# A change to a kernel

A Trainium2 kernel in Tile for eight cores. Each change is traced through the code before it is run; then its result is given, and at the end why.

## The inputs

From the reference program:

~~~python
D_MODEL = 1024
BATCH = 1
SEQ = 512
DEPTH = 1
D_PLE = 256
M_HEADS = 4
M_QK = 128
M_V = 256
M_WIDTH = M_HEADS * M_V
M_CHUNK = 64
CONV_W = 4
A_HEADS = 8
A_DH = 64
A_WIDTH = A_HEADS * A_DH
IDX_HEADS = 8
IDX_DH = 64
TOPK_MAX = 256
Q_BLOCK = 128
REL_BUCKETS = 32
REL_MAX_DIST = 128
D_MIX = M_WIDTH + A_WIDTH
EPS = 1e-6
PROJ_SIZES = [
    M_HEADS * M_QK,
    M_HEADS * M_QK,
    M_WIDTH,
    M_WIDTH,
    M_WIDTH,
    2 * M_HEADS,
    A_WIDTH,
    A_WIDTH,
    A_WIDTH,
    A_WIDTH,
    IDX_HEADS * IDX_DH,
    IDX_DH,
    IDX_HEADS,
]
PROJ_TOTAL = int(sum(PROJ_SIZES))
SPLIT_POINTS = [int(v) for v in np.cumsum(PROJ_SIZES)[:-1]]
kernel_name = "hybrid_mlstm_dsa_parallel_heads"
_drawn_inputs = setup_float32
def setup_float32(seed: int = 0) -> dict:
    key = jax.random.key(0)
    ks = jax.random.split(key, 16)
    f32 = jnp.float32
    x = jax.random.normal(ks[0], (BATCH, SEQ, D_MODEL), f32)
    p = jax.random.normal(ks[1], (DEPTH, BATCH, SEQ, D_PLE), f32)
    w_in = jax.random.normal(ks[2], (DEPTH, D_MODEL, PROJ_TOTAL), f32) * D_MODEL ** -0.5
    i_bias = 0.1 * jax.random.normal(ks[3], (DEPTH, M_HEADS), f32)
    f_bias = jnp.linspace(3.0, 6.0, M_HEADS, dtype=f32)[None] + 0.1 * jax.random.normal(ks[4], (DEPTH, M_HEADS), f32)
    b_gate = jnp.concatenate([i_bias, f_bias], axis=-1)
    conv_w = jax.random.normal(ks[5], (DEPTH, CONV_W, 2 * M_HEADS * M_QK), f32) * CONV_W ** -0.5
    w_out = jax.random.normal(ks[6], (DEPTH, D_MIX, D_MODEL), f32) * D_MIX ** -0.5
    norm_in = 1.0 + 0.1 * jax.random.normal(ks[7], (DEPTH, D_MODEL), f32)
    m_norm = 1.0 + 0.1 * jax.random.normal(ks[8], (DEPTH, M_WIDTH), f32)
    rel_bias = 0.5 * jax.random.normal(ks[9], (REL_BUCKETS, A_HEADS), f32)
    w_ple = jax.random.normal(ks[10], (DEPTH, D_PLE, D_MODEL), f32) * D_PLE ** -0.5
    w_ple_gate = jax.random.normal(ks[11], (DEPTH, D_MODEL, D_MODEL), f32) * D_MODEL ** -0.5
    norm_final = 1.0 + 0.1 * jax.random.normal(ks[12], (D_MODEL,), f32)
    return {"x": x, "p": p, "w_in": w_in, "b_gate": b_gate, "conv_w": conv_w, "w_out": w_out,
            "norm_in": norm_in, "m_norm": m_norm, "rel_bias": rel_bias, "w_ple": w_ple,
            "w_ple_gate": w_ple_gate, "norm_final": norm_final}
def setup_float32(seed=0):
    import zlib
    import numpy as np
    out = dict(_drawn_inputs(seed))
    spreads = {}
    factors = {}
    for name, (base, spread) in spreads.items():
        noise = np.random.default_rng([zlib.crc32(name.encode()), seed]).standard_normal(out[name].shape)
        drawn = base * np.exp(spread * noise) if base else spread * noise
        out[name] = __import__('jax').numpy.asarray(drawn.astype(out[name].dtype))
    for name, factor in factors.items():
        out[name] = (out[name] * factor).astype(out[name].dtype)
    return out
def setup_inputs():
    return {k: jnp.asarray(v).astype(jnp.bfloat16) for k, v in setup_float32(0).items()}
~~~

## The kernel

This version passes the check below.

~~~python
import math
import numpy as np
from concourse import mybir
import concourse.bass as bass
from concourse.libnrt import PhysicalAddress, logical_to_physical_core_id
from concourse.replica_groups import get_cc_xor_peer_info
f32 = mybir.dt.float32
bf = mybir.dt.bfloat16
ALU = mybir.AluOpType
AF = mybir.ActivationFunctionType
AX = mybir.AxisListType
ET = mybir.EngineType
CORES = ("core_a", "core_b", "hbm")
EPS = 1e-6
BIG = 1e30
GRP = [list(range(8))]
def input_shard_spec():
    return {"p": (None, None, CORES, None), "x": (None, CORES, None), "m_norm": (None, CORES)}
def _bf16(a):
    import ml_dtypes
    return np.ascontiguousarray(a.astype(ml_dtypes.bfloat16))
def _constants():
    p = np.arange(128)
    rowsel = np.zeros((12, 4, 128))
    for i in range(4):
        for part in range(3):
            rowsel[part * 4 + i, i, :] = 1.0
    dist = np.maximum(511 - np.arange(1024), 0)
    lg = np.log(np.maximum(dist, 1).astype(np.float32) / np.float32(16))
    large = 16 + (lg / np.float32(math.log(8.0)) * np.float32(16)).astype(np.int32)
    bucket = np.where(dist < 16, dist, np.minimum(large, 31))
    onehot = (np.arange(32)[:, None] == bucket[None, 320:576]).astype(np.float64)
    onehot[31, :] -= 1.0
    half = p // 64
    t = p % 64
    mask = np.zeros((8, 128, 256))
    for c in range(8):
        s = half[:, None] * 256 + np.arange(256)[None, :]
        mask[c] = np.where(s <= (c * 64 + t)[:, None], 0.0, -BIG)
    return _bf16(onehot), _bf16(mask), _bf16(rowsel.reshape(12, 512))
def kernel(tc, ins, outs):
    nc = tc.nc
    V, S, G, T = nc.vector, nc.scalar, nc.gpsimd, nc.tensor
    oh_np, mask_np, rs_np = _constants()
    oh_d = nc.inline_tensor(oh_np, name="k_oh")
    mask_d = nc.inline_tensor(mask_np, name="k_mask")
    rs_d = nc.inline_tensor(rs_np, name="k_rs")
    win = ins["w_in"][0]
    x_d = ins["x"][0]
    with tc.sbuf_pool(name="sb", bufs=1) as sb, \
            tc.sbuf_pool(name="wk", bufs=2) as wk, \
            tc.psum_pool(name="ps", bufs=4) as ps, \
            tc.tile_pool(name="dr", bufs=1, space=bass.MemoryType.DRAM) as drp:
        def mm_tile(shape, dt=f32, name="mm"):
            return ps.tile(shape, dt, name=name, tag="mm", bufs=3)
        def ms_tile(shape, dt=f32, name="ms"):
            return ps.tile(shape, dt, name=name, tag="ms", bufs=1)
        def lg_tile(shape, dt=f32, name="lg"):
            return ps.tile(shape, dt, name=name, tag="lg", bufs=4)
        def st(shape, name, dt=bf):
            return sb.tile(shape, dt, name=name)
        def dma(out, in_):
            return nc.sync.dma_start(out=out, in_=in_)
        def wload(tile_ap, off, n, k0=0, k1=8):
            return dma(tile_ap, win[128 * k0:128 * k1, bass.ds(off, n)].rearrange("(k p) n -> p k n", p=128))
        ikr = st([128, 8, 64], "ikr")
        uT = st([128, 8, 512], "uT")
        uTv = uT[:].rearrange("p k (r t) -> p k r t", r=8)
        qr = st([128, 8, 64], "qr")
        kr = st([128, 9, 512], "kr")
        vr = st([128, 8, 4, 64], "vr")
        azr = st([128, 8, 64], "azr")
        hr = st([128, 8, 2, 64], "hr")
        mxr = st([1, 8, 64], "mxr")
        g8r = st([128, 9, 8], "g8r", f32)
        qkx = st([128, 2, 512], "qkx")
        evs = [st([128, 8, 256], "ev%d" % f) for f in range(2)]
        wrm = st([128, 512], "wrm")
        V.memset(wrm[:], 0.0)
        ones_b = st([128, 128], "ones_b")
        G.memset(ones_b[:], 1.0)
        ident_t = st([128, 128], "ident")
        G.affine_select(out=ident_t[:], in_=ones_b[:], pattern=[[-1, 128]], compare_op=ALU.is_equal, fill=0.0, base=0, channel_multiplier=1)
        ident = ident_t[:]
        def after(inst, dep):
            tc.add_manual_dep(inst.ins, dep.ins.name, mybir.DependencyInfo(mybir.DependencyClass.Sync, mybir.DependencyReason.DATA), reason="queue order")
        with tc.manual_schedule(engines={ET.PE, ET.Activation, ET.DVE, ET.Pool, ET.SP}), \
                tc.collective(replica_groups=GRP, shared_outs=[ikr[:], uT[:], qr[:], kr[:], vr[:], azr[:], hr[:], mxr[:], qkx[:], g8r[:]] + [e[:] for e in evs], sems=13) as cc:
            s_ik, s_u, s_q, s_k, s_v, s_z, s_h, s_m, s_x, s_l, s_g, *s_os = cc.sems
            local = nc.gpsimd.remote_dma_broadcast_local_sem_inc
            def bc(*a, **k):
                return cc.remote_dma_broadcast_einops(*a, local_sem=s_l, **k)
            def token():
                return G.memset(tokt[:], 0.0)
            pair_t = st([128, 2, 64], "pair_b")
            G.affine_select(out=pair_t[:], in_=ones_b[:].rearrange("p (a b) -> p a b", a=2), pattern=[[0, 2], [-1, 64]], compare_op=ALU.is_equal, fill=0.0, base=0, channel_multiplier=1)
            G.affine_select(out=pair_t[:], in_=pair_t[:], pattern=[[0, 2], [-1, 64]], compare_op=ALU.not_equal, fill=1.0, base=-64, channel_multiplier=1)
            pair = st([128, 128], "pair", f32)
            G.tensor_copy(pair[:], pair_t[:].rearrange("p a b -> p (a b)"))
            ceps1 = st([128, 1], "ceps1", f32)
            G.memset(ceps1[:], EPS)
            iqbd = st([128, 4, 2, 64], "iqbd")
            G.memset(iqbd[:], 0.0)
            V.memset(qr[:], 0.0)
            V.memset(evs[1][:], 0.0)
            x2 = st([128, 512], "x2")
            dma(x2[:], x_d.rearrange("t (d f) -> d t f", d=2))
            gn8 = st([8, 128], "gn8")
            nc.sync.dma_start(out=gn8[:], in_=ins["norm_in"][0].rearrange("(k p) -> k p", p=128))
            wik = st([128, 8, 72], "wik")
            S.dma_start(out=wik[:], in_=win[:, 6664:6736].rearrange("(k p) n -> p k n", p=128))
            wiq = st([128, 8, 512], "wiq")
            for q in range(4):
                dma(wiq[:, 2 * q:2 * q + 2, :], win[256 * q:256 * q + 256, 6152:6664].rearrange("(k p) n -> p k n", p=128))
            pid = nc.sync.partition_id()
            head = pid // 2
            wif = st([128, 8, 8], "wif")
            dma(wif[:], win[:, 4096:4104].rearrange("(k p) n -> p k n", p=128))
            maskc = st([128, 256], "maskc")
            dma(maskc[:], mask_d[bass.ds(pid, 1), :, :].rearrange("a p f -> (a p) f"))
            oh = st([32, 256], "oh")
            dma(oh[:], oh_d[:, :])
            rb = st([32, 8], "rb")
            dma(rb[:], ins["rel_bias"][:, :])
            bg = st([128, 8], "bg")
            dma(bg[:], ins["b_gate"][0:1, :].to_broadcast([128, 8]))
            w2 = st([128, 8, 128], "w2")
            wload(w2[:, 0:4, 0:64], pid * 64 + 4104, 64, 0, 4)
            wload(w2[:, 0:4, 64:128], pid * 64 + 4616, 64, 0, 4)
            S.preload_act_table_set("natural_log_exp_and_others")
            tokt = st([128, 1], "tokt", f32)
            delta = pair_t[:, 0, :]
            gpid = nc.gpsimd.partition_id()
            ghead = gpid // 2
            Lx = st([128, 129], "Lx", f32)
            G.memset(Lx[:, 0:1], 3e38)
            mrg = st([128, 130], "mrg", f32)
            G.memset(mrg[:, 129:130], -0.1 * BIG)
            bias = st([128, 4, 640], "bias")
            G.memset(bias[:], 0.0)
            def warm(n):
                wp = mm_tile([128, 512], name="wp")
                for _ in range(n):
                    T.matmul(wp[:], lhsT=wrm[:, 0:128], rhs=wrm[:], start=True, stop=True)
            warm(5)
            tp = mm_tile([128, 4, 2, 64], bf, name="tp")
            for c in range(4):
                T.transpose(tp[:, c, :, :].rearrange("p a b -> p (a b)"), x2[:, 128 * c:128 * c + 128], ident)
            ssq = st([128, 1], "ssq", f32)
            sqj = st([128, 512], "sqj")
            S.activation(out=sqj[:], in_=x2[:], func=AF.Square, accum_out=ssq[:])
            gcp = mm_tile([128, 8], bf, name="gcp")
            T.transpose(gcp[:], gn8[:], ident[0:8, 0:8])
            gcol = st([128, 8], "gcol", f32)
            V.tensor_copy(gcol[:], gcp[:])
            xg = st([128, 8, 64], "xg")
            V.tensor_tensor(out=xg[:].rearrange("p (d c) t -> p c d t", d=2), in0=tp[:], in1=gcol[:].rearrange("p (d c) -> p c d", d=2).unsqueeze(3).broadcast_to([128, 4, 2, 64]), op=ALU.mult)
            ssp = ms_tile([128, 64], name="ssp")
            T.matmul(ssp[:], lhsT=ssq[:].broadcast_to([128, 128]), rhs=pair[:, 0:64], start=True, stop=True)
            rstd = st([128, 64], "rstd", f32)
            S.activation(out=rstd[:], in_=ssp[:], func=AF.Ln, scale=1.0 / 1024, bias=ceps1[:])
            S.activation(out=rstd[:], in_=rstd[:], func=AF.Exp, scale=-0.5)
            warm(3)
            uTo = st([128, 8, 64], "uTo")
            for hf in range(2):
                V.tensor_tensor(out=uTo[:, 4 * hf:4 * hf + 4, :], in0=xg[:, 4 * hf:4 * hf + 4, :], in1=rstd[:].unsqueeze(1).broadcast_to([128, 4, 64]), op=ALU.mult)
            ikp = mm_tile([128, 64], name="ikp")
            for k in range(8):
                for d in range(2):
                    T.matmul(ikp[64 * d:64 * d + 64, :], lhsT=wik[:, k, 0:64], rhs=uTo[:, k, :], start=k == 0, stop=k == 7)
            iko = st([128, 64], "iko")
            S.activation(out=iko[:], in_=ikp[:], func=AF.Copy)
            n_ik = bc(ikr[:], iko[:], remote_sem=s_ik, repeat="R p f -> S p R f")
            n_u = bc(uTv, uTo[:], remote_sem=s_u, repeat="R p k f -> S p k R f")
            tok_u = token()
            cc.wait_inc(s_ik, n_ik, acquire=[ikr[:]])
            cc.wait_inc(s_u, n_u, acquire=[uT[:]])
            iwp = ms_tile([128, 4], name="iwp")
            for k in range(8):
                for d in range(2):
                    T.matmul(iwp[64 * d:64 * d + 64, :], lhsT=uTo[:, k, :], rhs=wik[:, k, 64 + d::2], start=k == 0, stop=k == 7)
            iqp = mm_tile([128, 4, 64], name="iqp")
            for k in range(8):
                for j in range(4):
                    T.matmul(iqp[:, j, :], lhsT=wiq[:, k, 128 * j:128 * j + 128], rhs=uTo[:, k, :], start=k == 0 and j == 0, stop=k == 7, skip_group_check=True)
            gp = mm_tile([64, 8], name="gp")
            for k in range(8):
                T.matmul(gp[:], lhsT=uTo[:, k, :], rhs=wif[:, k, :], start=k == 0, stop=k == 7)
            iws = st([128, 4], "iws", f32)
            V.tensor_scalar(out=iws[:], in0=iwp[:], scalar1=float(64 ** -0.5 * 8 ** -0.5), scalar2=None, op0=ALU.mult)
            wsel = st([128, 4, 64], "wsel")
            V.tensor_tensor(out=wsel[:], in0=delta.unsqueeze(1).broadcast_to([128, 4, 64]), in1=iws[:].unsqueeze(2).broadcast_to([128, 4, 64]), op=ALU.mult)
            V.memset(evs[0][:], 0.0)
            S.activation(out=iqbd[0:64, :, 0, :], in_=iqp[0:64], func=AF.Copy)
            S.activation(out=iqbd[64:128, :, 1, :], in_=iqp[64:128], func=AF.Copy)
            g8o = st([64, 8], "g8o", f32)
            S.activation(out=g8o[:], in_=gp[:], func=AF.Copy)
            for arm in tc.SwitchCoreId([ET.Pool], n=128):
                par = arm.logical & 1
                n_g = bc(g8r[64 * par:64 * par + 64, 1 - par:9 - par, :], g8o[:], remote_sem=s_g, repeat="R p f -> S p R f")
            cc.wait_inc(s_g, n_g, acquire=[g8r[:]])
            after(wload(w2[:, 4:8, 0:64], pid * 64 + 4104, 64, 4, 8), tok_u)
            wload(w2[:, 4:8, 64:128], pid * 64 + 4616, 64, 4, 8)
            wv = st([128, 8, 192], "wv")
            for k0 in (0, 4):
                wload(wv[:, k0:k0 + 4, 0:128], pid * 128 + 1024, 128, k0, k0 + 4)
                wload(wv[:, k0:k0 + 4, 128:192], pid * 64 + 5128, 64, k0, k0 + 4)
            po = st([64, 256], "po")
            dma(po[:], ins["p"][0, 0])
            small = st([5, 128], "small")
            dma(small[0:4, :], ins["conv_w"][0][:, bass.ds(head * 128 + (pid % 2) * 512, 128)])
            dma(small[4:5, :], ins["m_norm"][:, :])
            rsl = st([12, 4, 128], "rsl")
            dma(rsl[:].rearrange("p a b -> p (a b)"), rs_d[:, :])
            wqk = st([128, 8, 128], "wqk")
            wload(wqk[:], head * 128 + (pid % 2) * 512, 128)
            wz = st([128, 8, 128], "wz")
            wload(wz[:], pid * 128 + 3072, 128)
            w3 = st([128, 8, 64], "w3")
            wload(w3[:], pid * 64 + 5640, 64)
            wo_ = st([128, 8, 128], "wo_")
            wload(wo_[:], pid * 128 + 2048, 128)
            bdr = drp.tile([8, 256], bf, name="bdr")
            b0 = bdr[:]
            wple = st([128, 2, 1024], "wple")
            wout = st([128, 12, 1024], "wout")
            wg = st([128, 8, 1024], "wg")
            gfin = st([128, 512], "gfin")
            sel_t = st([128, 2, 2, 64], "sel")
            G.affine_select(out=sel_t[:], in_=ones_b[:].unsqueeze(1).broadcast_to([128, 2, 128]).rearrange("p j (a b) -> p j a b", a=2), pattern=[[-64, 2], [0, 2], [-1, 64]], compare_op=ALU.is_equal, fill=0.0, base=0, channel_multiplier=1)
            sel = sel_t[:].rearrange("p j a b -> p j (a b)")
            ones_f = st([128, 128], "ones_f", f32)
            G.memset(ones_f[:], 1.0)
            tri_t = st([128, 128], "tri", f32)
            G.affine_select(out=tri_t[:], in_=ones_f[:], pattern=[[1, 128]], compare_op=ALU.is_ge, fill=0.0, base=0, channel_multiplier=-1)
            zer = st([128, 512], "zer", f32)
            G.memset(zer[:], 0.0)
            swap_t = st([128, 128], "swap", f32)
            G.affine_select(out=swap_t[:], in_=zer[:, 0:128], pattern=[[-1, 128]], compare_op=ALU.not_equal, fill=1.0, base=64, channel_multiplier=1)
            G.affine_select(out=swap_t[:], in_=swap_t[:], pattern=[[-1, 128]], compare_op=ALU.not_equal, fill=1.0, base=-64, channel_multiplier=1)
            flip_t = st([128, 128], "flip")
            G.affine_select(out=flip_t[:], in_=zer[:, 0:128], pattern=[[1, 128]], compare_op=ALU.not_equal, fill=1.0, base=-63, channel_multiplier=1)
            G.affine_select(out=flip_t[:], in_=flip_t[:], pattern=[[1, 128]], compare_op=ALU.not_equal, fill=1.0, base=-191, channel_multiplier=1)
            flip, tri, swap = flip_t[:], tri_t[:], swap_t[:]
            mhalf = st([128, 1], "mhalf", f32)
            G.memset(mhalf[:], -0.5)
            pad = st([128, 515], "pad")
            G.memset(pad[:, 0:3], 0.0)
            qkscale = st([128, 1], "qkscale", f32)
            G.memset(qkscale[0:64], 0.125)
            G.memset(qkscale[64:128], 1.0)
            c1e18 = st([128, 1], "c1e18", f32)
            G.memset(c1e18[:], 1e-18)
            ceps = st([128, 1], "ceps", f32)
            G.memset(ceps[:], float(math.log(EPS)))
            k256 = st([1, 128], "k256")
            G.memset(k256[:], 256.0)
            rel = st([128, 4, 512], "rel")
            for j in range(4):
                qk = lg_tile([128, 512], name="qk")
                T.matmul(qk[:], lhsT=iqbd[:, j, :, :], rhs=ikr[:], start=True, stop=True)
                if j % 2 == 0:
                    S.activation(out=rel[:, j, :], in_=qk[:], func=AF.Relu)
                else:
                    V.tensor_scalar(out=rel[:, j, :], in0=qk[:], scalar1=0.0, scalar2=None, op0=ALU.max)
            scp = mm_tile([128, 256], name="scp")
            for j in range(4):
                for hf in range(2):
                    T.matmul(scp[64 * hf:64 * hf + 64, :], lhsT=wsel[:, j, :], rhs=rel[:, j, 256 * hf:256 * hf + 256], start=j == 0, stop=j == 3)
            sc0 = st([128, 256], "sc0", f32)
            V.tensor_tensor(out=sc0[:], in0=scp[:], in1=maskc[:], op=ALU.add)
            scw = st([128, 256], "scw", f32)
            marks = []
            def topk(r0, r1):
                for r in range(r0, r1):
                    src = sc0 if r == 0 else scw
                    marks.append(V.max(out=Lx[:, 1 + 8 * r:9 + 8 * r], in_=src[:]))
                    if r < 15:
                        V.match_replace(out=scw[:], in_to_replace=Lx[:, 1 + 8 * r:9 + 8 * r], in_values=src[:], imm_value=-3e38)
            topk(0, 8)
            bsb = st([8, 256], "bsb")
            bp = mm_tile([8, 256], name="bp")
            T.matmul(bp[:], lhsT=rb[:], rhs=oh[:], start=True, stop=True)
            S.activation(out=bsb[:], in_=bp[:], func=AF.Copy)
            def proj(w, name, m=128):
                pt = mm_tile([m, 512], name=name)
                for k in range(8):
                    T.matmul(pt[:], lhsT=w[:, k, :], rhs=uT[:, k, :], start=k == 0, stop=k == 7)
                return pt
            def wpart(t, name, a, b):
                return dma(t[:, a:b, :], ins[name][0][128 * a:128 * b, :].rearrange("(k p) n -> p k n", p=128))
            warm(4)
            p2 = proj(w2, "p2")
            qkT = st([128, 512], "qkT")
            gi = st([128, 4, 2], "gi", f32)
            G.tensor_tensor(out=gi[:].unsqueeze(3), in0=g8r[:, 1::2, :].rearrange("p i (a h) -> p i a h", a=2)[:, :, :, bass.ds(ghead, 1)],
                            in1=bg[:].rearrange("p (a h) -> p a h", a=2)[:, :, bass.ds(ghead, 1)].unsqueeze(1).broadcast_to([128, 4, 2, 1]), op=ALU.add)
            fabs = st([128, 4], "fabs", f32)
            S.activation(out=fabs[:], in_=gi[:, :, 1], func=AF.Abs)
            S.activation(out=fabs[:], in_=fabs[:], func=AF.Exp, scale=-1.0)
            lf = st([128, 4], "lf", f32)
            S.activation(out=lf[:], in_=gi[:, :, 1], func=AF.Relu, scale=-1.0)
            S.activation(out=fabs[:], in_=fabs[:], func=AF.Ln, bias=1.0)
            G.tensor_tensor(out=lf[:], in0=lf[:], in1=fabs[:], op=ALU.add)
            pl = st([128, 3], "pl", f32)
            G.tensor_copy(pl[:, 0:1], lf[:, 0:1])
            for q in (1, 2):
                G.tensor_tensor(out=pl[:, q:q + 1], in0=pl[:, q - 1:q], in1=lf[:, q:q + 1], op=ALU.add)
            pvs = [lg_tile([128, 192], name="pv") for _ in range(4)]
            def pvmm(k0, k1):
                for k in range(k0, k1):
                    for i in range(4):
                        T.matmul(pvs[i][:], lhsT=uT[:, k, 128 * i:128 * i + 128], rhs=wv[:, k, :], start=k == 0, stop=k == 7)
            bp_ = ms_tile([128, 4], name="bcum")
            pvmm(0, 1)
            T.matmul(bp_[:], lhsT=tri, rhs=lf[:], start=True, stop=False, skip_group_check=True)
            T.matmul(bp_[:, 1:4], lhsT=ones_f[:], rhs=pl[:], start=False, stop=True, skip_group_check=True)
            ab = st([128, 2, 4], "ab", f32)
            S.activation(out=ab[:, 1, :], in_=bp_[:], func=AF.Copy, scale=-1.0)
            S.activation(out=qkT[:], in_=p2[:], func=AF.Copy, scale=qkscale[:])
            qs = qkT[0:64, :].rearrange("p (s f) -> p s f", s=8)
            G.tensor_tensor(out=ab[:, 0, :], in0=gi[:, :, 0], in1=ab[:, 1, :], op=ALU.subtract)
            abv = ab[:, 0, :]
            parts = st([128, 3, 4], "parts")
            res = st([128, 2, 4], "res", f32)
            G.tensor_copy(parts[:, 0, :], abv)
            G.tensor_tensor(out=res[:, 0, :], in0=abv, in1=parts[:, 0, :], op=ALU.subtract)
            G.tensor_copy(parts[:, 1, :], res[:, 0, :])
            G.tensor_tensor(out=res[:, 1, :], in0=res[:, 0, :], in1=parts[:, 1, :], op=ALU.subtract)
            G.tensor_copy(parts[:, 2, :], res[:, 1, :])
            for arm in tc.SwitchCoreId([ET.Pool], n=128):
                par = arm.logical & 1
                hs = slice(64 * par, 64 * par + 64)
                n_q = bc(qr[hs], qs, remote_sem=s_q, rearrange="R p S f -> S p R f")
                n_k = bc(kr[hs, 1 - par:9 - par, :], qkT[64:128, :], remote_sem=s_k, repeat="R p f -> S p R f")
            cc.wait_inc(s_q, n_q, acquire=[qr[:]])
            cc.wait_inc(s_k, n_k, acquire=[kr[:]])
            lnc = st([128, 4], "lnc", f32)
            G.tensor_scalar(out=lnc[:], in0=ab[:, 0, :], scalar1=float(math.log(128 ** -0.5)), scalar2=None, op0=ALU.add)
            dma(bdr[:], bsb[:])
            pvmm(1, 6)
            trp = ms_tile([12, 128], bf, name="trp")
            T.transpose(trp[:], parts[:].rearrange("p a b -> p (a b)"), ident)
            trs = st([12, 128], "trs")
            S.activation(out=trs[:], in_=trp[:], func=AF.Copy)
            pvmm(6, 8)
            rw = mm_tile([128, 4, 128], name="rw")
            for i in range(4):
                T.matmul(rw[:, i, :], lhsT=rsl[:, i, :], rhs=trs[:], start=True, stop=True)
            vm = st([128, 4, 192], "vm")
            for i in range(4):
                vm_i = S.activation(out=vm[:, i, :], in_=pvs[i][:], func=AF.Copy)
            n_v = bc(vr[:], vm[:, :, 128:192], remote_sem=s_v, repeat="R p a f -> S p R a f")
            cc.wait_inc(s_v, n_v, acquire=[vr[:]])
            colp = ms_tile([128, 16], bf, name="colp")
            T.transpose(colp[:, 0:5], small[:, :], ident[0:5, 0:5])
            cols = st([128, 5], "cols", f32)
            S.activation(out=cols[:], in_=colp[:, 0:5], func=AF.Copy)
            diag = st([128, 4, 128], "diag")
            G.tensor_tensor(out=diag[:], in0=ident.unsqueeze(1).broadcast_to([128, 4, 128]),
                            in1=cols[:, 0:4].unsqueeze(2).broadcast_to([128, 4, 128]), op=ALU.mult)
            mn4 = st([128, 1], "mn4", f32)
            G.tensor_scalar(out=mn4[:], in0=cols[:, 4:5], scalar1=0.5, scalar2=None, op0=ALU.mult)
            M = st([128, 512], "M", f32)
            V.tensor_tensor_scan(out=M[:], data0=rw[:].rearrange("p a b -> p (a b)"), data1=zer[:], initial=0.0, op0=ALU.max, op1=ALU.max)
            mcs = st([128, 4], "mcs", f32)
            mcp = ms_tile([128, 4], name="mcp")
            topk(8, 16)
            for d in range(2):
                i_ = dma(bias[64 * d:64 * d + 64, :, bass.ds(pid * 64, 192)], bass.AP(tensor=b0.tensor, offset=b0.offset + 256 * d, ap=[[1, 64], [512, 4], [1, 192]]))
                if d == 0:
                    after(i_, vm_i)
            wpart(wout, "w_out", 8, 10)
            E = st([128, 4, 512], "E")
            for i in range(4):
                S.activation(out=E[:, i, 128 * i:512], in_=M[:, 128 * i:512], func=AF.Exp, scale=-1.0, bias=lnc[:, i:i + 1])
                dsl = E[:, i, 128 * i:128 * i + 128]
                G.affine_select(out=dsl, in_=dsl, pattern=[[1, 128]], compare_op=ALU.is_ge, fill=0.0, base=0, channel_multiplier=-1)
            pq = proj(wqk, "pmq")
            S.activation(out=pad[:, 3:515], in_=pq[:], func=AF.Copy)
            S.preload_act_table_set("silu_and_others")
            for c in range(4):
                T.matmul(mcp[:, c:c + 1], lhsT=M[0:1, 128 * c:128 * c + 128], rhs=ones_f[0:1, 0:1], start=True, stop=True, skip_group_check=True)
            S.activation(out=mcs[:], in_=mcp[:], func=AF.Copy)
            nmc = st([128, 4], "nmc", f32)
            G.tensor_tensor(out=nmc[:], in0=mcs[:], in1=ab[:, 1, :], op=ALU.add)
            pz = lg_tile([128, 512], name="pz")
            for k in range(8):
                T.matmul(pz[:], lhsT=wz[:, k, :], rhs=uT[:, k, :], start=k == 0, stop=k == 7)
            sz = st([128, 512], "sz")
            S.activation(out=sz[:], in_=pz[:], func=AF.Silu)
            pT = st([128, 2, 64], "pT")
            ptp = mm_tile([128, 2, 64], bf, name="ptp")
            for k in range(2):
                T.transpose(ptp[:, k, :], po[:, 128 * k:128 * k + 128], ident[0:64, 0:64])
            pc = mm_tile([128, 512], name="pc")
            for j in range(4):
                T.matmul(pc[:], lhsT=diag[:, j, :], rhs=pad[:, j:j + 512], start=j == 0, stop=j == 3)
            S.activation(out=pT[:], in_=ptp[:], func=AF.Copy)
            qko = st([128, 512], "qko")
            qko_i = S.activation(out=qko[:], in_=pc[:], func=AF.Silu)
            S.preload_act_table_set("exp_and_others")
            p3 = mm_tile([128, 256], name="p3")
            for k in range(8):
                for d in range(2):
                    T.matmul(p3[64 * d:64 * d + 64, :], lhsT=w3[:, k, :], rhs=uT[:, k, 256 * d:256 * d + 256], start=k == 0, stop=k == 7)
            azT = st([64, 512], "azT")
            for d in range(2):
                S.activation(out=azT[:, 256 * d:256 * d + 256], in_=p3[64 * d:64 * d + 64, :], func=AF.Copy)
            szm = st([128, 512], "szm")
            S.activation(out=szm[:], in_=sz[:], func=AF.Copy, scale=mn4[:])
            azs = azT[:].rearrange("p (s f) -> p s f", s=8)
            for arm in tc.SwitchCoreId([ET.Pool], n=128):
                par = arm.logical & 1
                peer = get_cc_xor_peer_info(arm.logical, 1, node_id_4=arm.node_id_4)
                cc.remote_dma(qkx[:, par, :], qko[:], remote_sem=s_x, pid=peer.peer_pid, routing_id=peer.peer_routing_id, dma_engine_mask=peer.peer_dma_mask, local_sem=s_l)
                n_z = bc(azr[64 * par:64 * par + 64], azs, remote_sem=s_z, rearrange="R p S f -> S p R f")
                G.tensor_copy(qkx[:, par, :], qko[:])
            wpart(wout, "w_out", 10, 12)
            after(wpart(wout, "w_out", 0, 2), qko_i)
            wpart(wout, "w_out", 2, 4)
            for dh in range(2):
                dma(gfin[64 * dh:64 * dh + 64, :], ins["norm_final"][512 * dh:512 * dh + 512].unsqueeze(0).to_broadcast([64, 512]))
            wpart(wple, "w_ple", 0, 2)
            cc.wait_inc(s_x, 16, acquire=[qkx[:]])
            cc.wait_inc(s_z, n_z, acquire=[azr[:]])
            qm, km = qkx[:, 0, :], qkx[:, 1, :]
            ms = ms_tile([128, 512], name="misc")
            lsw, dcol, rsb = ms[:, 0:129], ms[:, 144:148], ms[:, 160:416].rearrange("p (j t) -> p j t", j=4)
            lgs = []
            def lgmm(j):
                lg = lg_tile([128, 512], name="lg")
                T.matmul(lg[:], lhsT=qr[:, 2 * j:2 * j + 2, :], rhs=kr[:, 2 * j + 1, :], start=True, stop=False, skip_group_check=True)
                T.matmul(lg[:], lhsT=flip, rhs=bias[:, j, 128:640], start=False, stop=False, skip_group_check=True)
                lgs.append(lg)
            def mkmm(j):
                for d in range(2):
                    T.matmul(lgs[j][:, 256 * d:256 * d + 256], lhsT=sel[:, d, :], rhs=msk[:], start=False, stop=True, skip_group_check=True)
            PT = st([128, 4, 512], "PT")
            def stmm(i, dst):
                T.matmul(dst, lhsT=km[:, 128 * i:128 * i + 128], rhs=qm[:, 128 * i:512], start=True, stop=True, skip_group_check=True)
            def ptmul(i, src):
                V.tensor_tensor(out=PT[:, i, 128 * i:512], in0=src, in1=E[:, i, 128 * i:512], op=ALU.mult)
            poo = mm_tile([128, 512], name="poo")
            for k in range(6):
                T.matmul(poo[:], lhsT=wo_[:, k, :], rhs=uT[:, k, :], start=k == 0, stop=False)
            st0 = mm_tile([128, 512], name="st0")
            stmm(0, st0[:])
            for k in range(6, 8):
                T.matmul(poo[:], lhsT=wo_[:, k, :], rhs=uT[:, k, :], start=False, stop=k == 7)
            to = st([128, 512], "to")
            S.activation(out=to[:], in_=poo[:], func=AF.Tanh, scale=0.5)
            S.activation(out=to[:], in_=to[:], func=AF.Copy, bias=1.0)
            azp = st([128, 4, 64], "azp")
            for d in range(2):
                sl = slice(64 * d, 64 * d + 64)
                S.activation(out=azp[sl], in_=azr[sl, d::2, :], func=AF.Tanh, scale=0.5)
            emc = st([128, 4], "emc", f32)
            S.activation(out=emc[:], in_=nmc[:], func=AF.Exp, scale=-2.0, bias=ceps[:])
            gt = st([128, 512], "gt")
            for f in range(2):
                fs = slice(256 * f, 256 * f + 256)
                G.tensor_tensor(out=gt[:, fs], in0=to[:, fs], in1=szm[:, fs], op=ALU.mult)
            T.matmul(lsw, lhsT=swap, rhs=Lx[:], start=True, stop=True, skip_group_check=True)
            ptmul(0, st0[:])
            thr = st([128, 1], "thr", f32)
            V.tensor_tensor(out=mrg[:, 0:129], in0=lsw[:, 128::-1], in1=Lx[:], op=ALU.min)
            V.reduce_max(out=thr[:], in_=mrg[:], axis=AX.X)
            msk = st([128, 256], "msk")
            V.tensor_scalar(out=msk[:], in0=sc0[:], scalar1=thr[:], scalar2=-BIG, op0=ALU.is_lt, op1=ALU.mult)
            st1 = mm_tile([128, 384], name="st1")
            stmm(1, st1[:])
            ptmul(1, st1[:])
            lgmm(0)
            st2 = mm_tile([128, 384], name="st2")
            stmm(2, st2[:, 0:256])
            stmm(3, st2[:, 256:384])
            ptmul(2, st2[:, 0:256])
            ptmul(3, st2[:, 256:384])
            feat = st([128, 12, 64], "feat")
            Ps = []
            hold = {}
            sm4 = st([128, 4], "sm4", f32)
            def rmax(j):
                nmx = wk.tile([128, 1], f32, name="nmx", bufs=4)
                V.reduce_max(out=nmx[:], in_=lgs[j][:], axis=AX.X, negate=True)
                P = wk.tile([128, 512], bf, name="P", bufs=4)
                S.activation(out=P[:], in_=lgs[j][:], func=AF.Exp, bias=nmx[:], accum_out=sm4[:, j:j + 1])
                Ps.append(P)
            def transp(j):
                pt_ = mm_tile([128, 4, 128], bf, name="ptp2")
                for c in range(4):
                    T.transpose(pt_[:, c, :], Ps[j][:, 128 * c:128 * c + 128], ident)
                hold[j] = pt_
            def evac(j, eng):
                pts = wk.tile([128, 4, 128], bf, name="pts", bufs=4)
                if eng is S:
                    S.activation(out=pts[:], in_=hold[j][:], func=AF.Copy)
                else:
                    V.tensor_copy(pts[:], hold[j][:])
                hold[j] = pts
            def av(j):
                for d in range(2):
                    h = 2 * j + d
                    for c in range(4):
                        T.matmul(haT[64 * d:64 * d + 64, j, :], lhsT=vr[:, h, c, :], rhs=hold[j][:, c, 64 * d:64 * d + 64], start=c == 0, stop=c == 3)
            hg = st([128, 8, 2, 64], "hg")
            nums = []
            def nummm(f):
                num = mm_tile([128, 256], name="num")
                lo, hi = 256 * f, 256 * f + 256
                for i in range(2 * f + 2):
                    a = max(lo, 128 * i)
                    T.matmul(num[:, a - lo:256], lhsT=vm[:, i, 0:128], rhs=PT[:, i, a:hi], start=i == 0, stop=i == 2 * f + 1, skip_group_check=True)
                nums.append(num)
            def amul(f):
                return V.tensor_tensor(out=hg[:, 4 * f:4 * f + 4, 0, :], in0=nums[f][:].rearrange("p (s f) -> p s f", s=4), in1=gt[:, 256 * f:256 * f + 256].rearrange("p (s f) -> p s f", s=4), op=ALU.mult)
            def nsq(f):
                S.activation(out=hg[:, 4 * f:4 * f + 4, 1, :], in_=nums[f][:].rearrange("p (s f) -> p s f", s=4), func=AF.Square)
            lgmm(1)
            mkmm(0)
            mkmm(1)
            rmax(0)
            nummm(0)
            nummm(1)
            for c in range(4):
                for i in range(c + 1):
                    T.matmul(dcol[:, c:c + 1], lhsT=PT[:, i, 128 * c:128 * c + 128], rhs=ones_b[:, 0:1], start=i == 0, stop=i == c, skip_group_check=True)
            dnc = st([128, 4], "dnc", f32)
            S.activation(out=dnc[:], in_=dcol, func=AF.Square, scale=float(EPS ** 0.5))
            nsq(0)
            nsq(1)
            mxc = st([128, 4], "mxc")
            amul(0)
            V.scalar_tensor_tensor(out=mxc[:], in0=emc[:], scalar=float(EPS * math.exp(56.0)), in1=dnc[:], op0=ALU.min, op1=ALU.max)
            lgmm(2)
            mxp = mm_tile([1, 4, 128], bf, name="mxp")
            for c in range(4):
                T.transpose(mxp[:, c, :], mxc[:, c:c + 1], ident)
            mkmm(2)
            amul_i = amul(1)
            mxs = st([1, 512], "mxs")
            V.tensor_copy(mxs[:], mxp[:].rearrange("p a b -> p (a b)"))
            rmax(1)
            lgmm(3)
            mkmm(3)
            rmax(2)
            transp(0)
            evac(0, V)
            rmax(3)
            n_h = bc(hr[:].rearrange("p r a f -> p r (a f)"), hg[:].rearrange("p s a f -> p s (a f)"), remote_sem=s_h, rearrange="R p S f -> S p R f")
            n_m = bc(mxr[:], mxs[:].rearrange("p (s f) -> p s f", s=8), remote_sem=s_m, rearrange="R p S f -> S p R f")
            G.tensor_scalar(out=azp[:], in0=azp[:], scalar1=1.0, scalar2=0.5, op0=ALU.add, op1=ALU.mult)
            for d in range(2):
                sl = slice(64 * d, 64 * d + 64)
                G.tensor_tensor(out=azp[sl], in0=azp[sl], in1=azr[sl, d::2, :], op=ALU.mult)
            after(wpart(wout, "w_out", 4, 6), amul_i)
            wpart(wout, "w_out", 6, 8)
            for k in (0, 4, 2):
                wpart(wg, "w_ple_gate", k, k + 2)
            for k in (6, 7):
                wpart(wg, "w_ple_gate", k, k + 1)
            cc.wait_inc(s_h, n_h, acquire=[hr[:]])
            cc.wait_inc(s_m, n_m, acquire=[mxr[:]])
            haT = lg_tile([128, 4, 64], name="haT")
            rcp = st([128, 4], "rcp", f32)
            def recip(j):
                V.reciprocal(out=rcp[:, j:j + 1], in_=sm4[:, j:j + 1])
            def rsbmm(j):
                for d in range(2):
                    sl = slice(64 * d, 64 * d + 64)
                    T.matmul(rsb[sl, j, :], lhsT=rcp[sl, j:j + 1].broadcast_to([64, 64]), rhs=pair[sl, 0:64], start=True, stop=True, skip_group_check=True)
            av(0)
            transp(1)
            evac(1, V)
            recip(0)
            recip(1)
            transp(2)
            evac(2, V)
            av(1)
            recip(2)
            av(2)
            transp(3)
            evac(3, V)
            recip(3)
            S.preload_act_table_set("natural_log_exp_and_others")
            ssm = lg_tile([128, 4, 64], name="ssm")
            for e in range(2):
                T.matmul(ssm[:], lhsT=ones_b[:], rhs=hr[:, e::2, 1, :], start=e == 0, stop=False, skip_group_check=True)
            T.matmul(ssm[:], lhsT=k256[:], rhs=mxr[0:1, 0::2, :], start=False, stop=True, skip_group_check=True)
            av(3)
            for j in range(4):
                rsbmm(j)
            azq = st([128, 4, 64], "azq", f32)
            V.tensor_tensor(out=azq[:], in0=rsb, in1=azp[:], op=ALU.mult)
            rsm = st([128, 4, 64], "rsm", f32)
            S.activation(out=rsm[:], in_=ssm[:], func=AF.Ln, scale=1.0 / 256, bias=c1e18[:])
            S.activation(out=rsm[:], in_=rsm[:], func=AF.Exp, scale=-0.5)
            S.preload_act_table_set("exp_and_others")
            V.tensor_tensor(out=feat[:, 8:12, :], in0=haT[:], in1=azq[:], op=ALU.mult)
            for hh in range(2):
                V.tensor_tensor(out=feat[:, 4 * hh:4 * hh + 4, :].rearrange("p (h e) t -> p h e t", e=2), in0=hr[:, 4 * hh:4 * hh + 4, 0, :].rearrange("p (h e) t -> p h e t", e=2),
                                in1=rsm[:, 2 * hh:2 * hh + 2, :].unsqueeze(2).broadcast_to([128, 2, 2, 64]), op=ALU.mult)
            plp = mm_tile([128, 512], name="plp")
            for k in range(2):
                for dh in range(2):
                    T.matmul(plp[64 * dh:64 * dh + 64, :], lhsT=pT[:, k, :], rhs=wple[:, k, 512 * dh:512 * dh + 512], start=k == 0, stop=k == 1)
            hNs = [lg_tile([128, 256], name="hN") for _ in range(2)]
            def hnmm(f, ks, last=False):
                for k in ks:
                    for dh in range(2):
                        T.matmul(hNs[f][64 * dh:64 * dh + 64, :], lhsT=feat[:, k, :], rhs=wout[:, k, 512 * dh + 256 * f:512 * dh + 256 * f + 256], start=False, stop=last and k == ks[-1], skip_group_check=True)
            for f in range(2):
                T.matmul(hNs[f][:], lhsT=ident, rhs=x2[:, 256 * f:256 * f + 256], start=True, stop=False, skip_group_check=True)
            for f in range(2):
                hnmm(f, (8, 9, 10, 11))
            hnmm(0, tuple(range(8)), True)
            hb = st([128, 512], "hb")
            hTp = mm_tile([128, 4, 2, 64], bf, name="hTp")
            hT = st([128, 8, 64], "hT")
            hTv = hT[:].rearrange("p (d c) t -> p c d t", d=2)
            hnmm(1, tuple(range(5)))
            for f in range(2):
                S.activation(out=hb[:, 256 * f:256 * f + 256], in_=hNs[f][:], func=AF.Copy)
                for c in (2 * f, 2 * f + 1):
                    T.transpose(hTp[:, c, :, :].rearrange("p a b -> p (a b)"), hb[:, 128 * c:128 * c + 128], ident)
                V.tensor_copy(hTv[:, 2 * f:2 * f + 2], hTp[:, 2 * f:2 * f + 2])
                if f == 0:
                    hnmm(1, (5, 6, 7), True)
            pleh = st([128, 512], "pleh")
            S.activation(out=pleh[:], in_=plp[:], func=AF.Copy, scale=0.5)
            xp = st([128, 512], "xp", f32)
            for f in range(2):
                V.tensor_tensor(out=xp[:, 256 * f:256 * f + 256], in0=hNs[f][:], in1=pleh[:, 256 * f:256 * f + 256], op=ALU.add)
            gNs = [mm_tile([128, 256], name="gN") for _ in range(2)]
            for k in (0, 1, 4, 5, 2, 3, 6, 7):
                for f in range(2):
                    for dh in range(2):
                        T.matmul(gNs[f][64 * dh:64 * dh + 64, :], lhsT=hT[:, k, :], rhs=wg[:, k, 512 * dh + 256 * f:512 * dh + 256 * f + 256], start=k == 0, stop=k == 7)
            cc.wait_inc(s_l, 9 * local + 16, acquire_for_writing=[g8o[:], iko[:], uTo[:], qkT[:], vm[:], azT[:], qko[:], hg[:], mxs[:]], block_collective=True)
            hp = st([128, 512], "hp", f32)
            th = st([128, 512], "th")
            s2 = st([128, 2], "s2", f32)
            junk = st([128, 512], "junk")
            for f in range(2):
                fs = slice(256 * f, 256 * f + 256)
                S.activation(out=th[:, fs], in_=gNs[f][:], func=AF.Tanh, scale=0.5)
            for f in range(2):
                fs = slice(256 * f, 256 * f + 256)
                V.tensor_tensor(out=th[:, fs], in0=th[:, fs], in1=pleh[:, fs], op=ALU.mult)
                V.tensor_tensor(out=hp[:, fs], in0=th[:, fs], in1=xp[:, fs], op=ALU.add)
                S.activation(out=junk[:, fs], in_=hp[:, fs], func=AF.Square, scale=1.0 / 32, accum_out=s2[:, f:f + 1])
            s2p = ms_tile([128, 1], name="s2p")
            for f in range(2):
                T.matmul(s2p[:], lhsT=pair[:], rhs=s2[:, f:f + 1], start=f == 0, stop=f == 1)
            r2 = st([128, 1], "r2", f32)
            V.tensor_scalar(out=r2[:], in0=s2p[:], scalar1=EPS, scalar2=None, op0=ALU.add)
            G.tensor_tensor(out=r2[:], in0=r2[:], in1=mhalf[:], op=ALU.pow)
            on = st([128, 512], "on")
            for f in range(2):
                fs = slice(256 * f, 256 * f + 256)
                V.scalar_tensor_tensor(out=on[:, fs], in0=hp[:, fs], scalar=r2[:], in1=gfin[:, fs], op0=ALU.mult, op1=ALU.mult)
            for arm in tc.SwitchCoreId([ET.Pool]):
                rank = arm.logical % 8
                if rank == 0:
                    for f in range(2):
                        cc.wait_inc(s_os[f], 80, acquire=[evs[f][:]])
                else:
                    peer = get_cc_xor_peer_info(arm.logical, rank, node_id_4=arm.node_id_4)
                    for f in range(2):
                        cc.remote_dma(evs[f][:, rank, :], on[:, 256 * f:256 * f + 256], remote_sem=s_os[f], pid=peer.peer_pid, routing_id=peer.peer_routing_id, dma_engine_mask=peer.peer_dma_mask)
            ov = outs[0][0].rearrange("(r t) d -> t r d", t=64)
            S.dma_start(out=outs[0][0][0:64, :].rearrange("t (d f) -> d t f", d=2), in_=on[:])
            for f in range(2):
                for dh in range(2):
                    (nc.sync, S)[dh].dma_start(out=ov[:, 1:8, 512 * dh + 256 * f:512 * dh + 256 * f + 256], in_=evs[f][64 * dh:64 * dh + 64, 1:8, :])
~~~

## The check

Each version is built for the chip and then run in the instruction-level simulator with its race detector on. The run must end, and the outputs must be finite and agree with the reference within bounds. A version can fail by a data race, a semaphore race, a deadlock, NaN or inf, wrong values, a read of memory that it has not written, or a refusal by the build. The simulator fills memory that was never written with NaN and refuses most reads of bytes that still belong to an earlier tile. Tile gives a tile its slot at its first write; tiles of one tag take their slots in the order in which the code first writes them, while other ready work may be reordered; a deadlock over slots is found when the kernel is built.

## Change 1, to the kernel above

~~~diff
--- before.py
+++ after.py
@@ -364,7 +364,7 @@
             M = st([128, 512], "M", f32)
             V.tensor_tensor_scan(out=M[:], data0=rw[:].rearrange("p a b -> p (a b)"), data1=zer[:], initial=0.0, op0=ALU.max, op1=ALU.max)
             mcs = st([128, 4], "mcs", f32)
-            mcp = ms_tile([128, 4], name="mcp")
+            dma(mcs[:].unsqueeze(2), M[0:1, :].rearrange("a (c p) -> p c a", c=4))
             topk(8, 16)
             for d in range(2):
                 i_ = dma(bias[64 * d:64 * d + 64, :, bass.ds(pid * 64, 192)], bass.AP(tensor=b0.tensor, offset=b0.offset + 256 * d, ap=[[1, 64], [512, 4], [1, 192]]))
@@ -379,9 +379,6 @@
             pq = proj(wqk, "pmq")
             S.activation(out=pad[:, 3:515], in_=pq[:], func=AF.Copy)
             S.preload_act_table_set("silu_and_others")
-            for c in range(4):
-                T.matmul(mcp[:, c:c + 1], lhsT=M[0:1, 128 * c:128 * c + 128], rhs=ones_f[0:1, 0:1], start=True, stop=True, skip_group_check=True)
-            S.activation(out=mcs[:], in_=mcp[:], func=AF.Copy)
             nmc = st([128, 4], "nmc", f32)
             G.tensor_tensor(out=nmc[:], in0=mcs[:], in1=ab[:, 1, :], op=ALU.add)
             pz = lg_tile([128, 512], name="pz")
@@ -399,7 +396,6 @@
             S.activation(out=pT[:], in_=ptp[:], func=AF.Copy)
             qko = st([128, 512], "qko")
             qko_i = S.activation(out=qko[:], in_=pc[:], func=AF.Silu)
-            S.preload_act_table_set("exp_and_others")
             p3 = mm_tile([128, 256], name="p3")
             for k in range(8):
                 for d in range(2):
@@ -414,10 +410,10 @@
                 par = arm.logical & 1
                 peer = get_cc_xor_peer_info(arm.logical, 1, node_id_4=arm.node_id_4)
                 cc.remote_dma(qkx[:, par, :], qko[:], remote_sem=s_x, pid=peer.peer_pid, routing_id=peer.peer_routing_id, dma_engine_mask=peer.peer_dma_mask, local_sem=s_l)
+                G.tensor_copy(qkx[:, par, :], qko[:])
                 n_z = bc(azr[64 * par:64 * par + 64], azs, remote_sem=s_z, rearrange="R p S f -> S p R f")
-                G.tensor_copy(qkx[:, par, :], qko[:])
-            wpart(wout, "w_out", 10, 12)
-            after(wpart(wout, "w_out", 0, 2), qko_i)
+            after(wpart(wout, "w_out", 10, 12), qko_i)
+            wpart(wout, "w_out", 0, 2)
             wpart(wout, "w_out", 2, 4)
             for dh in range(2):
                 dma(gfin[64 * dh:64 * dh + 64, :], ins["norm_final"][512 * dh:512 * dh + 512].unsqueeze(0).to_broadcast([64, 512]))
@@ -455,6 +451,7 @@
             for d in range(2):
                 sl = slice(64 * d, 64 * d + 64)
                 S.activation(out=azp[sl], in_=azr[sl, d::2, :], func=AF.Tanh, scale=0.5)
+            S.preload_act_table_set("natural_log_exp_and_others")
             emc = st([128, 4], "emc", f32)
             S.activation(out=emc[:], in_=nmc[:], func=AF.Exp, scale=-2.0, bias=ceps[:])
             gt = st([128, 512], "gt")
@@ -479,13 +476,16 @@
             ptmul(3, st2[:, 256:384])
             feat = st([128, 12, 64], "feat")
             Ps = []
+            nms = []
             hold = {}
             sm4 = st([128, 4], "sm4", f32)
             def rmax(j):
                 nmx = wk.tile([128, 1], f32, name="nmx", bufs=4)
                 V.reduce_max(out=nmx[:], in_=lgs[j][:], axis=AX.X, negate=True)
+                nms.append(nmx)
+            def pexp(j):
                 P = wk.tile([128, 512], bf, name="P", bufs=4)
-                S.activation(out=P[:], in_=lgs[j][:], func=AF.Exp, bias=nmx[:], accum_out=sm4[:, j:j + 1])
+                S.activation(out=P[:], in_=lgs[j][:], func=AF.Exp, bias=nms[j][:], accum_out=sm4[:, j:j + 1])
                 Ps.append(P)
             def transp(j):
                 pt_ = mm_tile([128, 4, 128], bf, name="ptp2")
@@ -504,7 +504,7 @@
                     h = 2 * j + d
                     for c in range(4):
                         T.matmul(haT[64 * d:64 * d + 64, j, :], lhsT=vr[:, h, c, :], rhs=hold[j][:, c, 64 * d:64 * d + 64], start=c == 0, stop=c == 3)
-            hg = st([128, 8, 2, 64], "hg")
+            hg = st([128, 2, 8, 64], "hg")
             nums = []
             def nummm(f):
                 num = mm_tile([128, 256], name="num")
@@ -514,47 +514,52 @@
                     T.matmul(num[:, a - lo:256], lhsT=vm[:, i, 0:128], rhs=PT[:, i, a:hi], start=i == 0, stop=i == 2 * f + 1, skip_group_check=True)
                 nums.append(num)
             def amul(f):
-                return V.tensor_tensor(out=hg[:, 4 * f:4 * f + 4, 0, :], in0=nums[f][:].rearrange("p (s f) -> p s f", s=4), in1=gt[:, 256 * f:256 * f + 256].rearrange("p (s f) -> p s f", s=4), op=ALU.mult)
+                return V.tensor_tensor(out=hg[:, 0, 4 * f:4 * f + 4, :], in0=nums[f][:].rearrange("p (s f) -> p s f", s=4), in1=gt[:, 256 * f:256 * f + 256].rearrange("p (s f) -> p s f", s=4), op=ALU.mult)
             def nsq(f):
-                S.activation(out=hg[:, 4 * f:4 * f + 4, 1, :], in_=nums[f][:].rearrange("p (s f) -> p s f", s=4), func=AF.Square)
+                S.activation(out=hg[:, 1, 4 * f:4 * f + 4, :], in_=nums[f][:].rearrange("p (s f) -> p s f", s=4), func=AF.Square)
             lgmm(1)
             mkmm(0)
             mkmm(1)
             rmax(0)
             nummm(0)
             nummm(1)
+            nsq(0)
+            nsq(1)
             for c in range(4):
                 for i in range(c + 1):
                     T.matmul(dcol[:, c:c + 1], lhsT=PT[:, i, 128 * c:128 * c + 128], rhs=ones_b[:, 0:1], start=i == 0, stop=i == c, skip_group_check=True)
             dnc = st([128, 4], "dnc", f32)
             S.activation(out=dnc[:], in_=dcol, func=AF.Square, scale=float(EPS ** 0.5))
-            nsq(0)
-            nsq(1)
+            pexp(0)
             mxc = st([128, 4], "mxc")
             amul(0)
             V.scalar_tensor_tensor(out=mxc[:], in0=emc[:], scalar=float(EPS * math.exp(56.0)), in1=dnc[:], op0=ALU.min, op1=ALU.max)
-            lgmm(2)
             mxp = mm_tile([1, 4, 128], bf, name="mxp")
             for c in range(4):
                 T.transpose(mxp[:, c, :], mxc[:, c:c + 1], ident)
-            mkmm(2)
             amul_i = amul(1)
             mxs = st([1, 512], "mxs")
             V.tensor_copy(mxs[:], mxp[:].rearrange("p a b -> p (a b)"))
             rmax(1)
+            pexp(1)
+            lgmm(2)
+            mkmm(2)
             lgmm(3)
             mkmm(3)
             rmax(2)
+            pexp(2)
+            rmax(3)
+            pexp(3)
             transp(0)
             evac(0, V)
-            rmax(3)
-            n_h = bc(hr[:].rearrange("p r a f -> p r (a f)"), hg[:].rearrange("p s a f -> p s (a f)"), remote_sem=s_h, rearrange="R p S f -> S p R f")
+            n_h = bc(hr[:], hg[:], remote_sem=s_h, rearrange="R p a S f -> S p R a f")
             n_m = bc(mxr[:], mxs[:].rearrange("p (s f) -> p s f", s=8), remote_sem=s_m, rearrange="R p S f -> S p R f")
             G.tensor_scalar(out=azp[:], in0=azp[:], scalar1=1.0, scalar2=0.5, op0=ALU.add, op1=ALU.mult)
             for d in range(2):
                 sl = slice(64 * d, 64 * d + 64)
                 G.tensor_tensor(out=azp[sl], in0=azp[sl], in1=azr[sl, d::2, :], op=ALU.mult)
-            after(wpart(wout, "w_out", 4, 6), amul_i)
+            wpart(wout, "w_out", 4, 5)
+            after(wpart(wout, "w_out", 5, 6), amul_i)
             wpart(wout, "w_out", 6, 8)
             for k in (0, 4, 2):
                 wpart(wg, "w_ple_gate", k, k + 2)
@@ -583,7 +588,6 @@
             transp(3)
             evac(3, V)
             recip(3)
-            S.preload_act_table_set("natural_log_exp_and_others")
             ssm = lg_tile([128, 4, 64], name="ssm")
             for e in range(2):
                 T.matmul(ssm[:], lhsT=ones_b[:], rhs=hr[:, e::2, 1, :], start=e == 0, stop=False, skip_group_check=True)
~~~

### Trace

1. The hunks, in order.
   - `mcp` (tag "ms", PSUM) is dropped. `mcs` is now filled by a DMA from `M[0:1, :]`, issued on SP before `topk(8, 16)`.
   - The four `mcp` matmuls and the ACT copy into `mcs` go.
   - The preload of "exp_and_others" after `qko` goes.
   - `G.tensor_copy(qkx[:, par, :], qko[:])` moves before the `azr` broadcast. The `after(..., qko_i)` moves from wout 0:2 to wout 10:12.
   - A preload of "natural_log_exp_and_others" is added before `emc`.
   - `rmax` is split into `rmax` and `pexp`, with list `nms`.
   - `hg` becomes [128, 2, 8, 64], and `amul`/`nsq` are re-indexed.
   - `nsq`, `pexp`, `lgmm(2)`, `mkmm(2)` and `rmax(3)` are reordered. `n_h` uses a new einops pattern.
   - wout 4:6 is split into 4:5 and 5:6. The later natural_log preload goes.

2. The `mcs` DMA. Source `M[0:1, :]` is [1, 512]; `"a (c p) -> p c a", c=4` gives [128, 4, 1] with p stepping 1 element, c stepping 128, a of one partition. The destination `mcs[:].unsqueeze(2)` is [128, 4, 1]. Shapes agree and both are f32, so SP casts nothing.
   Question: is the source legal for a DMA? The Trainium skill's DMA page says an SBUF-side pattern takes its partition from dim 0 only and applies later steps inside that row. Here the source's dim 0 after the rearrange is p, a free-dimension step, and the partition dim a has moved last with size 1.

3. What the hardware would see: pattern [[1,128],[128,4],[row,1]] on an SBUF tensor. Two readings are possible: the first entry is the partition step, or the builder keeps the flat element step. In flat indexing, a step of 1 element is not a step of one row of 512 elements. The SBUF page's compute-engine rule demands exactly one row; for DMA the DMA page says a non-leading dim stepping whole partitions mis-addresses. Here the non-leading dim that steps a whole partition has count 1, so it never moves. The leading dim steps 4 bytes rather than a partition.
   Does the passing code have such a form? Its SBUF-side DMA patterns, such as `wload` and `dma(bdr[:], bsb[:])`, keep the partition first. The nearest is `gn8`, whose rearrange is on the DRAM side. So this form is new. The page also says "neuron-cc rejects only the plain transposed form (NCC_IBIR661/662)". The pattern here is a transposed SBUF view: partition moved out of dim 0. That names a refusal for a plain transposed SBUF access; whether one partition with a size-1 dim counts is not settled by the printed lines.

4. If it is accepted, the values: mcs[p, c] = M[0, 128c + p]. The removed matmul gave out[m, 0] = M[0, 128c + m] * 1. The same values arrive, in full f32. All rows of M are equal because `rw` comes from `rsl`, whose 128 columns are the same in each `rsl[:, i, :]`. The DMA has 512 descriptors of 4 bytes, and k divides both 128s, so 16 engines carry 32 each, far below 65,535.

5. Ordering around the DMA. M is written by `V.tensor_tensor_scan` just before in the code, and Tile tracks the read after write. The `mcs` reader is `nmc` on G, which waits for the DMA. SP order: the DMA waits for the scan, then the bias DMAs follow. The scan needs `rw`, which needs `trs`, `parts` and `g8r`; those need DMAs issued earlier (`tri` is Pool-made; `rsl` and `wv` are loaded earlier). `bdr` is written earlier too. The bias loads have `after(i_, vm_i)`, itself independent of SP's later work. DVE's earlier `topk(0, 8)` needs nothing later. No cycle.

6. PSUM tag "ms" has bufs=1. Order was colp, mcp, misc; now colp, misc. `colp` is read by ACT into `cols`; misc's first write, `lsw`, waits for its release. One tile fewer, so nothing to block.

7. `qkx` move. On G each arm now runs remote_dma (reads `qko`), `tensor_copy` into qkx[:, par], then the `azr` broadcast. The peer writes qkx[:, par_peer], the other half. `acquire=[qkx[:]]` still comes after. The broadcast needs `azT`, made by ACT from `p3`; the copy needs `qko` only. Nothing there waits on the broadcast. The count 16 on s_x and 9 * local + 16 are unchanged: nine broadcasts (ik, u, g, q, k, v, z, h, m).

8. `after(wout 10:12, qko_i)`: `qko` needs `pad`, `pc` and `diag`, fed by `wqk` and `small`, both loaded before. `p3` needs `w3`, loaded before. wout 0:2 now follows in SP order; it has no data dependence. Closed.

9. Activation tables. After `qko` Silu the active set is silu. Next come Copy, then Tanh (`to`, `azp`), then the added preload, Exp for `emc`, Exp for P, Square, Ln, Exp, then the kept preload of exp for the final Tanh. The page says a load is put before each activation that needs one, so a missing Tanh costs a load or silu holds it; values hold.

10. `pexp` split. `nmx` and `P` have bufs=4 and four tiles each, so no reuse. `pexp(j)` reads `nms[j]` in order 0, 1, 2, 3 and `Ps` is filled in that order. `transp(0)` follows `pexp(3)`, so `Ps[0]` exists. `sm4` columns are written by `pexp` before `recip`.

11. Tag "lg", 4 slots: qk×4, pv×4, pz, lg0..lg3, haT, ssm, hN×2. lg0..lg3 can all be held. lg3 takes pz's slot or an earlier one, freed by `sz`. haT needs lg0 freed: `pexp(0)` and `rmax(0)` both precede. ssm needs lg1, hN lg2 and lg3. Fine. Tag "mm", 3 slots: st1, st2, num0, num1, mxp, ptp2. The nums are freed by `nsq` and `amul`, `mxp` by `mxs`. On ACT, `nsq(0)`, `nsq(1)` come before `dnc`; neither needs `dcol`. On DVE, `rmax(1)` precedes `rmax(2)`, whose PE work `mkmm(3)` follows mxp; mxp needs `mxc`, which DVE wrote before. No cycle.

12. `hg` layout. `amul(f)` writes hg[:, 0, 4f:4f+4, :], [128, 4, 64], matching `nums` split by s=4. Pattern "R p a S f -> S p R a f" maps hg [128, 2, 8, 64] with R senders to hr [128, 8, 2, 64]; hr[p, R, a, f] = hg_R[p, a, S, f], the same as before. Runs are now 64 elements, two per destination, instead of one 128-run. The other calls use three-dim patterns; `n_u` already uses four on the left of its output. `n_h` is waited by its returned value, so a changed increment is carried.

13. wout 4:5 and 5:6 cover 4:6 between them; wpart shapes are [128, 1, 1024]. `amul_i` is DVE work that depends on nothing later on SP.

14. Weighing. Ordering, slots and counts close. The riskiest access is the transposed SBUF source of `mcs`: leading dim a free step, partition dim of size 1. A refusal by a partition-step rule would come at build, before any run. The printed lines show no such rule for a single partition, and the step's flat meaning gives correct values. The `n_h` pattern is a smaller risk of the same kind. The forecast is a pass, with build refusal as the chief alternative.

Verdict before the run: it passes the check (chance of passing: 66 in 100).

### Result

The version was refused by the build.

~~~text
ValueError: I-905: neuron-cc cannot compile the DMA traced at kernel.py:79. Its source access pattern on M_902 is [[1, 128], [128, 4], [1, 1]] ([step, count] in elements, after Bass reshaped it to match the other side), starting at element 0. Dim 0 has a step of 1, but dim 0 on SB visits partitions, which are 512 elements apart in this tensor. To stay inside one partition, make that partition dim 0 with a count of 1 and put the steps in later dims, for example tile[p : p + 1, :].rearrange("o (a b) -> o a b", b=...). To visit several partitions, step a multiple of 512 elements, or issue one DMA for each step of dim 0.
~~~

## Trying a fix

Steps 2 and 3 found it: I-905 names M_902, and [[1, 128], [128, 4], [1, 1]] is the `mcs` source, stepping 1 where partitions lie 512 apart. Both SBUF sides need partitions in dim 0; a DRAM tile between them, like `bdr`, permits that and keeps the DMA route.

~~~diff
--- before.py
+++ after.py
@@ -365,5 +365,7 @@
             V.tensor_tensor_scan(out=M[:], data0=rw[:].rearrange("p a b -> p (a b)"), data1=zer[:], initial=0.0, op0=ALU.max, op1=ALU.max)
             mcs = st([128, 4], "mcs", f32)
-            dma(mcs[:].unsqueeze(2), M[0:1, :].rearrange("a (c p) -> p c a", c=4))
+            mdr = drp.tile([1, 512], f32, name="mdr")
+            dma(mdr[:], M[0:1, :])
+            dma(mcs[:].unsqueeze(2), mdr[:].rearrange("a (c p) -> p c a", c=4))
             topk(8, 16)
             for d in range(2):
~~~

The store reads `M[0:1, :]` with its partition first, the load writes `mcs` partition by partition, and the transposing steps fall on DRAM only. Tile makes the load wait for the store through `mdr`, as it does for `bdr`, so `mcs[p, c]` is still `M[0, 128c + p]`. The tile adds 2 KiB of DRAM and one SP transfer. The chief risk left is a fault that the refusal hid, such as the four-dimension `n_h` pattern. A pass is likely. Chance of passing: 83 in 100.

The patched version passed the check.

The pass confirms that `mcs` filled through `mdr` is accepted and gives right values, and that the unchanged `n_h` pattern holds in this version; the patched version was not run on a chip. The patch cures the fault for the check, at the price of a DRAM tile and a second DMA in series on SP.

## Why change 1 failed

An SBUF operand of a DMA takes its partitions from dim 0, and every later step stays inside the partition's row. The rule comes from the Trainium skill's DMA page, and the build enforces it for this pattern. Before the change, matmuls read slices of `M[0:1, :]` with the partition in front and did the move from row to column through PSUM, so no DMA had to transpose an SBUF view.

On a chip. The build refuses this version, so no program exists and nothing reaches a chip.

The trace in hindsight. Steps 2 and 3 found the place: step 3 wrote "The leading dim steps 4 bytes rather than a partition" and noted that the form was new. It then left the matter open as "not settled by the printed lines", and step 14 set it aside because of the single partition. The size-1 dim was beside the point, since the dim in front has count 128 and a free step, which the DMA page's rule already decides against. Step 14's "the step's flat meaning gives correct values" relied on a reading that the page denies.

Smaller slips decided nothing. Step 11 calls `mkmm(3)` the PE work of `rmax(2)`; `rmax(2)` reads `lgs[2]`, written by `lgmm(2)` and `mkmm(2)`, which also follow `mxp`, so its conclusion stands. Step 9 lists the Exp for P before Square, but `nsq` and `dnc` come before `pexp(0)`. Step 12 overlooks `n_v`, whose pattern has as many dims as that of `n_u`, and `n_q`, `n_z` and `n_m`, whose "R p S f" also has four on the left. Step 4's values hold for the intended transfer only; the patched version makes that transfer through DRAM.

To carry over. When a change adds a DMA with a rearranged SBUF operand, write out the resulting [step, count] list and check that dim 0 steps whole rows of that tensor, or has count 1, and that the later dims stay inside the row; a free-axis dim with a count above 1 moved to the front fails even when the partition slice is a single row.
